# Mixer branch stage on the tensor engine: one more matmul into a head-transpose PSUM bank after the last head turns

A Trainium2 kernel in raw Bass, reviewed for correctness before it was run.

## The reference

~~~python
import math
import jax, jax.numpy as jnp
from jax import lax
import numpy as np
D_MODEL = 1024
BATCH = 1
SEQ = 256
DEPTH = 2
D_FF = 2816
MLA_HEADS = 4
MLA_Q_LORA = 384
MLA_KV_LORA = 256
MLA_NOPE = 128
MLA_ROPE = 64
MLA_V = 128
MLA_W = MLA_HEADS * MLA_V
MLSTM_HEADS = 4
MLSTM_DH = 128
MLSTM_W = MLSTM_HEADS * MLSTM_DH
MLSTM_CONV = 4
RET_HEADS = 4
RET_DH = 128
RET_W = RET_HEADS * RET_DH
N_BRANCH = 3
Q_BLOCK = 128
CHUNK = 128
ROPE_THETA = 10000.0
NORM_EPS = 1e-5
NEG_INF = -1e30
DN_ALPHA = (2 * DEPTH) ** 0.25
DN_BETA = (8 * DEPTH) ** -0.25
IN_SPLITS = (MLA_Q_LORA, MLA_KV_LORA, MLA_ROPE,
             MLSTM_W, MLSTM_W, MLSTM_W,
             MLSTM_HEADS, MLSTM_HEADS, MLSTM_W,
             RET_W, RET_W, RET_W, RET_W,
             N_BRANCH * D_MODEL)
IN_COLS = sum(IN_SPLITS)
kernel_name = 'hybrid_mla_mlstm_retention_macaron_deepnorm'
def _split_cols(z, sizes):
    out = []
    start = 0
    for n in sizes:
        out.append(z[..., start:start + n])
        start += n
    return out
def _layer_norm(x, g, b):
    xf = x.astype(jnp.float32)
    mu = jnp.mean(xf, axis=-1, keepdims=True)
    var = jnp.mean(jnp.square(xf - mu), axis=-1, keepdims=True)
    return ((xf - mu) * lax.rsqrt(var + NORM_EPS) * g + b).astype(x.dtype)
def _rms_norm(x, g):
    xf = x.astype(jnp.float32)
    y = xf * lax.rsqrt(jnp.mean(jnp.square(xf), axis=-1, keepdims=True) + NORM_EPS)
    return (y * g).astype(x.dtype)
def _head_norm(x, g, n_heads):
    b, s, w = x.shape
    xf = x.astype(jnp.float32).reshape(b, s, n_heads, w // n_heads)
    mu = jnp.mean(xf, axis=-1, keepdims=True)
    var = jnp.mean(jnp.square(xf - mu), axis=-1, keepdims=True)
    y = ((xf - mu) * lax.rsqrt(var + NORM_EPS)).reshape(b, s, w)
    return (y * g).astype(x.dtype)
def _swiglu(x, w_gate, w_up, w_down):
    return (jax.nn.silu(x @ w_gate) * (x @ w_up)) @ w_down
def _rope(x, pos):
    half = x.shape[-1] // 2
    inv_freq = ROPE_THETA ** (-jnp.arange(half, dtype=jnp.float32) / half)
    ang = pos.astype(jnp.float32)[:, :, None, None] * inv_freq
    cos, sin = jnp.cos(ang), jnp.sin(ang)
    xf = x.astype(jnp.float32)
    x1, x2 = xf[..., :half], xf[..., half:]
    return jnp.concatenate([x1 * cos - x2 * sin, x2 * cos + x1 * sin], axis=-1).astype(x.dtype)
def _causal_dwconv(x, w, b):
    k, c = w.shape
    y = lax.conv_general_dilated(x, w[:, None, :], window_strides=(1,), padding=[(k - 1, 0)],
                                 dimension_numbers=('NWC', 'WIO', 'NWC'), feature_group_count=c)
    return y + b
def _to_chunks(t):
    b, s = t.shape[:2]
    t = t.reshape(b, s // CHUNK, CHUNK, *t.shape[2:])
    return jnp.moveaxis(t, 3, 1)
def _from_chunks(t):
    b, h, nc, l, d = t.shape
    return jnp.moveaxis(t, 1, 3).reshape(b, nc * l, h * d)
def _mla_attention(q_nope, q_rope, k_nope, k_rope, v):
    b, s, h, _ = q_nope.shape
    nb = s // Q_BLOCK
    scale = (MLA_NOPE + MLA_ROPE) ** -0.5
    key_pos = jnp.arange(s)
    def blocks(t):
        return jnp.moveaxis(t.reshape(b, nb, Q_BLOCK, *t.shape[2:]), 1, 0)
    def attend(args):
        qn, qr, blk = args
        sc = (jnp.einsum('bqhd,bkhd->bhqk', qn, k_nope)
              + jnp.einsum('bqhd,bkd->bhqk', qr, k_rope)).astype(jnp.float32) * scale
        q_pos = blk * Q_BLOCK + jnp.arange(Q_BLOCK)
        sc = jnp.where(key_pos[None, :] <= q_pos[:, None], sc, NEG_INF)
        p = jax.nn.softmax(sc, axis=-1).astype(v.dtype)
        return jnp.einsum('bhqk,bkhd->bqhd', p, v)
    out = lax.map(attend, (blocks(q_nope), blocks(q_rope), jnp.arange(nb)))
    return jnp.moveaxis(out, 0, 1).reshape(b, s, h * v.shape[-1])
def _mlstm(q, k, v, i_pre, f_pre):
    d = q.shape[-1]
    q, k, v = _to_chunks(q), _to_chunks(k * (d ** -0.5)), _to_chunks(v)
    ig = _to_chunks(i_pre.astype(jnp.float32))
    lf = _to_chunks(jax.nn.log_sigmoid(f_pre.astype(jnp.float32)))
    g = jnp.cumsum(lf, axis=-1)
    g_last = g[..., -1]
    w_loc = g_last[..., None] - g + ig
    m_loc = jnp.max(w_loc, axis=-1)
    e_loc = jnp.exp(w_loc - m_loc[..., None])
    c_loc = jnp.einsum('bhcl,bhcld,bhcle->bhcde', e_loc, k, v)
    n_loc = jnp.einsum('bhcl,bhcld->bhcd', e_loc, k)
    def step(carry, xs):
        c, n, m = carry
        gl, ml, cl, nl = xs
        m_new = jnp.maximum(gl + m, ml)
        a = jnp.exp(gl + m - m_new)
        bsc = jnp.exp(ml - m_new)
        c_new = a[..., None, None] * c + bsc[..., None, None] * cl
        n_new = a[..., None] * n + bsc[..., None] * nl
        return (c_new, n_new, m_new), (c, n, m)
    bb, hh = q.shape[:2]
    init = (jnp.zeros((bb, hh, d, v.shape[-1]), jnp.float32),
            jnp.zeros((bb, hh, d), jnp.float32),
            jnp.zeros((bb, hh), jnp.float32))
    xs = (jnp.moveaxis(g_last, 2, 0), jnp.moveaxis(m_loc, 2, 0),
          jnp.moveaxis(c_loc, 2, 0), jnp.moveaxis(n_loc, 2, 0))
    _, (c_prev, n_prev, m_prev) = lax.scan(step, init, xs)
    c_prev = jnp.moveaxis(c_prev, 0, 2)
    n_prev = jnp.moveaxis(n_prev, 0, 2)
    m_prev = jnp.moveaxis(m_prev, 0, 2)
    causal = jnp.tril(jnp.ones((CHUNK, CHUNK), dtype=bool))
    log_d = jnp.where(causal, g[..., :, None] - g[..., None, :] + ig[..., None, :], -jnp.inf)
    a_inter = g + m_prev[..., None]
    m_j = jnp.maximum(a_inter, jnp.max(log_d, axis=-1))
    p = jnp.exp(log_d - m_j[..., None])
    e_inter = jnp.exp(a_inter - m_j)
    qk = jnp.einsum('bhcjd,bhcsd->bhcjs', q, k) * p
    num = (jnp.einsum('bhcjs,bhcse->bhcje', qk, v)
           + e_inter[..., None] * jnp.einsum('bhcjd,bhcde->bhcje', q, c_prev))
    den = jnp.sum(qk, axis=-1) + e_inter * jnp.einsum('bhcjd,bhcd->bhcj', q, n_prev)
    h = num / jnp.maximum(jnp.abs(den), jnp.exp(-m_j))[..., None]
    return _from_chunks(h)
def _retention(q, k, v):
    d = q.shape[-1]
    n_heads = q.shape[2]
    log_gamma = jnp.log(1.0 - 2.0 ** (-5.0 - jnp.arange(n_heads, dtype=jnp.float32)))
    q, k, v = _to_chunks(q), _to_chunks(k * (d ** -0.5)), _to_chunks(v)
    idx = jnp.arange(CHUNK, dtype=jnp.float32)
    causal = jnp.tril(jnp.ones((CHUNK, CHUNK), dtype=bool))
    decay = jnp.exp(jnp.where(causal, (idx[:, None] - idx[None, :]) * log_gamma[:, None, None], -jnp.inf))
    intra = jnp.einsum('bhcjs,bhcse->bhcje',
                       jnp.einsum('bhcjd,bhcsd->bhcjs', q, k) * decay[None, :, None], v)
    w_state = jnp.exp((CHUNK - 1 - idx)[None, :] * log_gamma[:, None])
    s_loc = jnp.einsum('hl,bhcld,bhcle->bhcde', w_state, k, v)
    g_chunk = jnp.exp(CHUNK * log_gamma)[None, :, None, None]
    def step(r, s_c):
        return g_chunk * r + s_c, r
    r0 = jnp.zeros((q.shape[0], n_heads, d, v.shape[-1]), jnp.float32)
    _, r_prev = lax.scan(step, r0, jnp.moveaxis(s_loc, 2, 0))
    r_prev = jnp.moveaxis(r_prev, 0, 2)
    xi = jnp.exp((idx + 1.0)[None, :] * log_gamma[:, None])
    inter = xi[None, :, None, :, None] * jnp.einsum('bhcjd,bhcde->bhcje', q, r_prev)
    return _from_chunks(intra + inter)
def _hybrid_mixer(x, pos, w_in, mla_q_norm_g, mla_w_uq, mla_kv_norm_g, mla_w_ukv,
                  mlstm_conv_w, mlstm_conv_b, mlstm_gate_b, mlstm_norm_g, ret_norm_g,
                  w_br_mla, w_br_mlstm, w_br_ret, gate_b, w_out):
    b, s, _ = x.shape
    z = x @ w_in
    (c_q, c_kv, k_r, mq, mk, mv, mi, mf, mo, rq, rk, rv, rg, gl) = _split_cols(z, IN_SPLITS)
    qh = (_rms_norm(c_q, mla_q_norm_g) @ mla_w_uq).reshape(b, s, MLA_HEADS, MLA_NOPE + MLA_ROPE)
    q_nope, q_rope = qh[..., :MLA_NOPE], _rope(qh[..., MLA_NOPE:], pos)
    kv = (_rms_norm(c_kv, mla_kv_norm_g) @ mla_w_ukv).reshape(b, s, MLA_HEADS, MLA_NOPE + MLA_V)
    k_nope, v_mla = kv[..., :MLA_NOPE], kv[..., MLA_NOPE:]
    k_rope = _rope(k_r[:, :, None, :], pos)[:, :, 0, :]
    y_mla = _mla_attention(q_nope, q_rope, k_nope, k_rope, v_mla)
    qk_c = jax.nn.silu(_causal_dwconv(jnp.concatenate([mq, mk], axis=-1), mlstm_conv_w, mlstm_conv_b))
    mq_c, mk_c = qk_c[..., :MLSTM_W], qk_c[..., MLSTM_W:]
    gates = jnp.concatenate([mi, mf], axis=-1) + mlstm_gate_b
    i_pre, f_pre = gates[..., :MLSTM_HEADS], gates[..., MLSTM_HEADS:]
    hs = (b, s, MLSTM_HEADS, MLSTM_DH)
    h_ml = _mlstm(mq_c.reshape(hs), mk_c.reshape(hs), mv.reshape(hs), i_pre, f_pre)
    y_mlstm = jax.nn.sigmoid(mo) * _head_norm(h_ml, mlstm_norm_g, MLSTM_HEADS)
    rs = (b, s, RET_HEADS, RET_DH)
    h_rt = _retention(_rope(rq.reshape(rs), pos), _rope(rk.reshape(rs), pos), rv.reshape(rs))
    y_ret = jax.nn.silu(rg) * _head_norm(h_rt, ret_norm_g, RET_HEADS)
    gate = jax.nn.sigmoid(gl.reshape(b, s, N_BRANCH, D_MODEL) + gate_b)
    merged = (gate[:, :, 0] * (y_mla @ w_br_mla)
              + gate[:, :, 1] * (y_mlstm @ w_br_mlstm)
              + gate[:, :, 2] * (y_ret @ w_br_ret))
    return merged @ w_out
def setup_inputs(seed: int = 0) -> dict:
    key = jax.random.key(seed)
    keys = jax.random.split(key, 32)
    def nrm(i, shape, scale):
        return scale * jax.random.normal(keys[i], shape, dtype=jnp.float32)
    def gain(i, n):
        return 1.0 + nrm(i, (DEPTH, n), 0.02)
    offs = jax.random.randint(keys[1], (BATCH, 1), 0, 4096, dtype=jnp.int32)
    positions = (offs + jnp.arange(SEQ, dtype=jnp.int32)[None, :]).astype(jnp.int32)
    f_bias = jnp.linspace(3.0, 6.0, MLSTM_HEADS, dtype=jnp.float32)[None, :] + nrm(15, (DEPTH, MLSTM_HEADS), 0.1)
    mlstm_gate_b = jnp.concatenate([nrm(14, (DEPTH, MLSTM_HEADS), 0.1), f_bias], axis=-1)
    return {
        'x': nrm(0, (BATCH, SEQ, D_MODEL), 1.0),
        'positions': positions,
        'ffn1_w_gate': nrm(2, (DEPTH, D_MODEL, D_FF), D_MODEL ** -0.5),
        'ffn1_w_up': nrm(3, (DEPTH, D_MODEL, D_FF), D_MODEL ** -0.5),
        'ffn1_w_down': nrm(4, (DEPTH, D_FF, D_MODEL), DN_BETA * D_FF ** -0.5),
        'ln1_g': gain(5, D_MODEL),
        'ln1_b': nrm(6, (DEPTH, D_MODEL), 0.02),
        'w_in': nrm(7, (DEPTH, D_MODEL, IN_COLS), D_MODEL ** -0.5),
        'mla_q_norm_g': gain(8, MLA_Q_LORA),
        'mla_w_uq': nrm(9, (DEPTH, MLA_Q_LORA, MLA_HEADS * (MLA_NOPE + MLA_ROPE)), MLA_Q_LORA ** -0.5),
        'mla_kv_norm_g': gain(10, MLA_KV_LORA),
        'mla_w_ukv': nrm(11, (DEPTH, MLA_KV_LORA, MLA_HEADS * (MLA_NOPE + MLA_V)), MLA_KV_LORA ** -0.5),
        'mlstm_conv_w': nrm(12, (DEPTH, MLSTM_CONV, 2 * MLSTM_W), MLSTM_CONV ** -0.5),
        'mlstm_conv_b': nrm(13, (DEPTH, 2 * MLSTM_W), 0.02),
        'mlstm_gate_b': mlstm_gate_b,
        'mlstm_norm_g': gain(16, MLSTM_W),
        'ret_norm_g': gain(17, RET_W),
        'w_br_mla': nrm(18, (DEPTH, MLA_W, D_MODEL), MLA_W ** -0.5),
        'w_br_mlstm': nrm(19, (DEPTH, MLSTM_W, D_MODEL), MLSTM_W ** -0.5),
        'w_br_ret': nrm(20, (DEPTH, RET_W, D_MODEL), RET_W ** -0.5),
        'gate_b': nrm(21, (DEPTH, N_BRANCH, D_MODEL), 0.02),
        'w_out': nrm(22, (DEPTH, D_MODEL, D_MODEL), DN_BETA * D_MODEL ** -0.5),
        'ln2_g': gain(23, D_MODEL),
        'ln2_b': nrm(24, (DEPTH, D_MODEL), 0.02),
        'ffn2_w_gate': nrm(25, (DEPTH, D_MODEL, D_FF), D_MODEL ** -0.5),
        'ffn2_w_up': nrm(26, (DEPTH, D_MODEL, D_FF), D_MODEL ** -0.5),
        'ffn2_w_down': nrm(27, (DEPTH, D_FF, D_MODEL), DN_BETA * D_FF ** -0.5),
        'ln3_g': gain(28, D_MODEL),
        'ln3_b': nrm(29, (DEPTH, D_MODEL), 0.02),
    }
def reference(x, positions, ffn1_w_gate, ffn1_w_up, ffn1_w_down, ln1_g, ln1_b, w_in,
              mla_q_norm_g, mla_w_uq, mla_kv_norm_g, mla_w_ukv, mlstm_conv_w, mlstm_conv_b,
              mlstm_gate_b, mlstm_norm_g, ret_norm_g, w_br_mla, w_br_mlstm, w_br_ret, gate_b,
              w_out, ln2_g, ln2_b, ffn2_w_gate, ffn2_w_up, ffn2_w_down, ln3_g, ln3_b):
    for l in range(DEPTH):
        x = _layer_norm(DN_ALPHA * x + 0.5 * _swiglu(x, ffn1_w_gate[l], ffn1_w_up[l], ffn1_w_down[l]),
                        ln1_g[l], ln1_b[l])
        mix = _hybrid_mixer(x, positions, w_in[l], mla_q_norm_g[l], mla_w_uq[l], mla_kv_norm_g[l],
                            mla_w_ukv[l], mlstm_conv_w[l], mlstm_conv_b[l], mlstm_gate_b[l],
                            mlstm_norm_g[l], ret_norm_g[l], w_br_mla[l], w_br_mlstm[l], w_br_ret[l],
                            gate_b[l], w_out[l])
        x = _layer_norm(DN_ALPHA * x + mix, ln2_g[l], ln2_b[l])
        x = _layer_norm(DN_ALPHA * x + 0.5 * _swiglu(x, ffn2_w_gate[l], ffn2_w_up[l], ffn2_w_down[l]),
                        ln3_g[l], ln3_b[l])
    return x
_drawn_inputs = setup_inputs
def setup_inputs(seed=0):
    import zlib
    import numpy as np
    out = dict(_drawn_inputs(seed))
    spreads = {}
    factors = {'mla_q_norm_g': 8.0,
     'mla_kv_norm_g': 8.0,
     'mlstm_conv_b': 8.0,
     'mlstm_norm_g': 8.0,
     'ret_norm_g': 8.0,
     'gate_b': 8.0}
    for name, (base, spread) in spreads.items():
        noise = np.random.default_rng([zlib.crc32(name.encode()), seed]).standard_normal(out[name].shape)
        drawn = base * np.exp(spread * noise) if base else spread * noise
        out[name] = __import__('jax').numpy.asarray(drawn.astype(out[name].dtype))
    for name, factor in factors.items():
        out[name] = (out[name] * factor).astype(out[name].dtype)
    return out
~~~

## The kernel before

This version passed the check below.

Parts that the change does not touch are left out, as marked.

~~~python
from contextlib import ExitStack
import concourse.bass as bass
import numpy as np
from concourse import mybir
F32 = mybir.dt.float32
F32R = mybir.dt.float32r
I32 = mybir.dt.int32
ALU = mybir.AluOpType
ACT = mybir.ActivationFunctionType
AX = mybir.AxisListType
P = 128
DEPTH, SEQ, D_MODEL, D_FF = 2, 256, 1024, 2816
TT = SEQ // P
KC = D_MODEL // P
HEADS, DH = 4, 128
ROPE = 64
Q_LORA, KV_LORA = 384, 256
QC, VC = Q_LORA // P, KV_LORA // P
CONV = 4
EPS = 1e-5
ALPHA = (2 * DEPTH) ** 0.25
MLA_SCALE = (DH + ROPE) ** -0.5
HEAD_SCALE = DH ** -0.5
NEG = -1e30
THETA = 10000.0
FB = 256
NF = D_FF // FB
UNIT = 2048
RING = 5
U_FFN = 3 * NF
MIX_FIXED, MIX_LOOP, MIX_OUT = 22, 18, 4
C2 = 228
U_MIX = MIX_FIXED + MIX_LOOP + MIX_OUT
U_LAYER = 2 * U_FFN + U_MIX
FFN_BASE = (0, U_FFN + U_MIX)
MIX_BASE = U_FFN
N_UNITS = DEPTH * U_LAYER
LINE, ROW, SHIFT = 64, 512, 16
C_MQ, C_MV, C_GATES, C_MO = 704, 1728, 2240, 2248
C_RQ, C_RK, C_RV, C_RG, C_GL = 2760, 3272, 3784, 4296, 4808
PARAM_SIZES = dict(ln_g=24, ln_b=24, q_g=QC, kv_g=VC, conv_w=CONV * 8, conv_b=8, ml_g=4, rt_g=4,
                   gate_b=24, i_b=1, f_b=1)
PARAM_AT, NPAR = {}, 0
# ... lines 44 to 46 left out
CONST_SIZES = dict(ident=P, ones=P, mask=384, pmask=384, decay=HEADS * 384, sel=HEADS * P,
                   invf=2, sign=2, eps=2, one=1)
CONST_AT, NCONST = {}, 0
# ... lines 50 to 52 left out
TWO_PI = 2 * np.pi
PI_A = float(np.float32(6.28125))
PI_B = float(np.float32(np.round((TWO_PI - PI_A) * 2 ** 19) / 2 ** 19))
PI_C = float(np.float32(TWO_PI - PI_A - PI_B))
PI_MAX = 3.1415925
ANGLE_STEPS = 12
ROUND = 1.5 * 2.0 ** 23
def constants():
# ... lines 61 to 63 left out
    c[:, at["ident"]:at["ident"] + P] = np.eye(P)
    c[:, at["ones"]:at["ones"] + P] = 1.0
    lower = np.where(i[None, :] <= i[:, None], 0.0, NEG)
    c[:, at["mask"]:at["mask"] + 128] = lower
# ... lines 68 to 85 left out
def build(nc, a):
# ... lines 87 to 98 left out
    def sem(name):
        return ctx.enter_context(nc.semaphore(name))
# ... lines 101 to 109 left out
    xhi, xlo = xpair[:, :, 0, :], xpair[:, :, 1, :]
    xf = sb("xf", [P, KC, SEQ])
    r_rows, r_y, r_b, r_qk, r_rq, r_rk = (region(n) for n in (3072, 24576, 15360, 8192, 4096, 4096))
    r_u2, r_mv = region(22656), region(4 * TT * HEADS * (DH + 1))
# ... lines 114 to 133 left out
    PADW = SEQ + CONV - 1
# ... lines 135 to 180 left out
    ps = ctx.enter_context(nc.psum_tensor("ps", [P, 8, 512], F32))
# ... lines 182 to 184 left out
    def par_col(l, name, n):
        o = PARAM_AT[name] + n
        return par_all[:, l, o:o + 1]
    ident, ones = C("ident"), C("ones")
    square_loaded, const_loaded = sem("square_loaded"), sem("const_loaded")
    x_loaded, out_stored = [sem(f"x_loaded{t}") for t in range(TT)], sem("out_stored")
# ... lines 191 to 265 left out
    MIX_SIZE = ([2048] * 4 + [KC * C2] + [2048] * 4 + [QC * 384] * 2 + [VC * 1024]
# ... lines 267 to 276 left out
    PROJ = ["c0", "c1", "c2", "qk0", "qk1", "qk2", "qk3", "qn0", "qr", "qn1", "kn0", "kn1", "v0", "v1",
            "rq0", "rq1", "rk0", "rk1", "rv0", "rv1", "mo0", "mo1", "rg0", "rg1"]
    SMALL = ["rms", "S0", "S1", "T0", "T1", "pv0", "S2", "S3", "pv1", "T2", "T3", "bc0"]
    BANK = {n: 4 + i % 4 for i, n in enumerate(PROJ)} | {n: i % 4 for i, n in enumerate(SMALL)}
# ... lines 281 to 283 left out
    GATE_BANK, BRANCH_BANK = (4, 5), (6, 7)
    FFN_GATE, FFN_UP, TILE_BANK = 6, 4, (6, 4)
# ... lines 286 to 403 left out
    def _(act):
# ... lines 405 to 450 left out
        def scale_x(stage, t):
            act.wait_ge(rows_turned, half_no(stage, t, 1))
            tok = slice(t * P, (t + 1) * P)
            for k in range(4, KC):
                src = ps[:, 5, (k - 4) * P:(k - 3) * P]
                if stage == 0:
                    last = act.activation(xf[:, k, tok], src, ACT.Copy)
                else:
                    l, w = (stage - 1) // 3, (stage - 1) % 3
                    last = act.activation(xf[:, k, tok], src, ACT.Identity, bias=par_col(l, "ln_b", 8 * w + k),
                                          scale=par_col(l, "ln_g", 8 * w + k))
            last.then_inc(x_upper, 1)
# ... lines 463 to 647 left out
    def _(dve):
# ... lines 649 to 712 left out
        def split_x(stage, t, half):
            part, tok = slice(4 * half, 4 * half + 4), slice(t * P, (t + 1) * P)
            dve.tensor_copy(xhi[:, part, tok], xf[:, part, tok]).then_inc(x_hi, 1)
            dve.wait_ge(x_hi, half_no(stage, t, half))
            dve.tensor_tensor(xlo[:, part, tok], xf[:, part, tok], xhi[:, part, tok].bitcast(F32),
                              ALU.subtract).then_inc(x_ready, 1)
        def scale_x(stage, t):
            dve.wait_ge(rows_turned, half_no(stage, t, 0))
            tok = slice(t * P, (t + 1) * P)
            if stage == 0:
                last = dve.tensor_copy(xf[:, 0:4, tok], ps[:, 4, :].rearrange("p (k n) -> p k n", k=4))
            else:
                l, w = (stage - 1) // 3, (stage - 1) % 3
                for k in range(4):
                    last = dve.tensor_scalar(xf[:, k, tok], ps[:, 4, k * P:(k + 1) * P], par_col(l, "ln_g", 8 * w + k),
                                             par_col(l, "ln_b", 8 * w + k), ALU.mult, ALU.add)
            last.then_inc(x_lower, 1)
# ... lines 730 to 1115 left out
    def _(pe):
# ... lines 1117 to 1141 left out
        def seed(t, half):
            for k in range(4 * half, 4 * half + 4):
                pe.matmul(ps[:, 2 * t + half, (k % 4) * P:(k % 4 + 1) * P], xf[:, k, t * P:(t + 1) * P],
                          ident, is_transpose=True, start=k % 4 == 0, stop=True, skip_group_check=True)
        def features(out, n, width, cols, xh, xl, n_k):
            wh, wl = slot(n, width)
# ... lines 1148 to 1178 left out
        def tokens(k, bank, kk, t_hi, t_lo, start, stop):
            wh, wl = slot(k, D_MODEL)
            cols = slice(512 * (bank % 2), 512 * (bank % 2) + 512)
            for i, (x, w) in enumerate(((t_hi, wh), (t_hi, wl), (t_lo, wh))):
                last = pe.matmul(ps[:, bank, :], x, w[:, kk, cols], start=start and i == 0, stop=stop and i == 2,
                                 skip_group_check=True)
            return last
        def chunks_of(t_hi, t_lo):
# ... lines 1187 to 1190 left out
        def tile_rows(n, t, pick):
            for bank in (2 * t, 2 * t + 1):
                for kk in range(2):
                    last = tokens(n, bank, kk, *pick(kk, t), False, True)
            return last
        def last_rows(n, pick, stage):
            for bank in range(4):
                for kk in range(2):
                    if bank == 2 and kk == 0:
                        tile_rows(n - 1, 1, pick[0]).then_inc(w_used, 1)
                        if stage < 3 * DEPTH:
                            turn_rows(stage, 0)
                    last = tokens(n, bank, kk, *pick[1](kk, bank // 2), False, True)
                    if kk == 1 and bank < 3:
                        last.then_inc(y_bank, 1)
# ... lines 1206 to 1295 left out
        def mixer(l):
# ... lines 1297 to 1310 left out
            def mla_scores(h):
                out = ps[:, BANK[f"S{h}"], :]
                for q, (lo_c, hi_c, n) in enumerate(((0, P, P), (P, 3 * P, SEQ))):
                    tok = slice(q * P, (q + 1) * P)
                    pe.matmul(out[:, lo_c:hi_c], q_nope[:, h, tok], k_nope[:, h, 0:n], start=True, stop=False)
                    last = pe.matmul(out[:, lo_c:hi_c], q_rope[:, h, tok], k_rope[:, 0:n], start=False, stop=True)
                last.then_inc(s_done, 1)
            def mla_turn(h):
                pe.wait_ge(s_probs, l * 4 + (h + 1))
                for src in range(3):
                    last = pe.transpose(ps[:, BANK[f"T{h}"], src * P:(src + 1) * P],
                                        sc[:, h % 2, src * P:(src + 1) * P], ident)
                last.then_inc(p_turned, 1)
            def values(out, v, h, probs):
                cols = slice(h * DH, (h + 1) * DH)
                pe.matmul(out[:, 0:SEQ], v[:, 0, cols], probs[:, 0:SEQ], start=True, stop=False)
                return pe.matmul(out[:, P:SEQ], v[:, 1, cols], probs[:, SEQ:384], start=False, stop=True)
            def mla_values(p):
                for i in range(2):
                    pe.wait_ge(p_copied, l * 4 + (2 * p + i + 1))
                    last = values(ps[:, BANK[f"pv{p}"], i * SEQ:(i + 1) * SEQ], v_mla, 2 * p + i, pt[:, i, :])
                last.then_inc(mla_done, 1)
            def token_values(outs, weights, v):
                pe.matmul(outs[0], weights[:, 0:P], v[0], start=True, stop=True)
                pe.matmul(outs[1], weights[:, P:SEQ], v[0], start=True, stop=False)
                return pe.matmul(outs[1], weights[:, SEQ:384], v[1], start=False, stop=True)
            def ret_values(p):
                for i in range(2):
                    pe.wait_ge(rt_probs, l * 4 + (2 * p + i + 1))
                    outs = [ps[:, BANK[f"rpv{p}"], (2 * i + t) * DH:(2 * i + t + 1) * DH] for t in range(TT)]
                    cols = slice((2 * p + i) * DH, (2 * p + i + 1) * DH)
                    last = token_values(outs, pt[:, i, :], [rv[:, t, cols] for t in range(TT)])
                last.then_inc(rt_summed, 1)
            def key_scores(job, q, k, h):
                out = ps[:, BANK[job], :]
                pe.matmul(out[:, 0:SEQ], k[:, h, 0:P], q[:, h, :], start=True, stop=True)
                return pe.matmul(out[:, SEQ:384], k[:, h, P:SEQ], q[:, h, P:SEQ], start=True, stop=True)
            def ml_scores(h):
                key_scores(f"mS{h}", ml_qk[:, 0:4, :], ml_qk[:, 4:8, :], h).then_inc(ml_scored, 1)
            def ret_scores(h):
                key_scores(f"rS{h}", rq, rk, h).then_inc(rt_scored, 1)
            def ml_values(h):
                outs = [ps[:, BANK[f"mpv{h}"], t * SEQ:t * SEQ + DH + 1] for t in range(TT)]
                pe.wait_ge(ml_probs, l * 4 + (h + 1))
                token_values(outs, sc[:, h % 2, :], [ml_v[:, t, h, :] for t in range(TT)]).then_inc(ml_summed, 1)
            def spread(p):
                pe.wait_ge(zeros_ready, 1)
                for i in range(2):
                    last = pe.matmul(ps[:, BANK[f"bc{p}"], i * SEQ:(i + 1) * SEQ], C("sel", P, (2 * p + i) * P),
                                     rows_all[:, 0:SEQ], start=True, stop=True)
                last.then_inc(bc_done, 1)
            def head_turn(n):
                pe.wait_ge(h_ready, l * 4 + (n + 1))
                for k in range(4):
                    last = pe.transpose(ps[:, BANK[f"hT{n}"], k * P:(k + 1) * P], hn[:, n, k * DH:(k + 1) * DH], ident)
                last.then_inc(h_turned, 1)
            def first_values(t, half):
                out, kks, first = ps[:, BANK[f"mv{t}"], :], range(4 * half, 4 * half + 4), 4 * half
                wh, wl = slot(m0 + half, 512)
                pe.wait_ge(w_lo, done_no(m0 + half))
                pe.wait_ge(x_hi, half_no(stage, t, half))
                tile_pass(out, wh, xhi, t, kks, first, start=half == 0)
                if t == 0 and half == 1:
                    turn_rows(stage, 1)
                pe.wait_ge(x_ready, half_no(stage, t, half))
                tile_pass(out, wh, xlo, t, kks, first)
                return tile_pass(out, wl, xhi, t, kks, first, stop=half == 1)
            first_values(0, 0)
            first_values(0, 1)
            first_values(1, 0).then_inc(w_used, 1)
            first_values(1, 1).then_inc(w_used, 1)
            project(2, "c0")
            project(3, "c1")
            pe.wait_ge(w_lo, done_no(m0 + 4))
            pe.wait_ge(v_copied, l * 6 + 1)
            features(ps[:, BANK["c2"], 0:SEQ], m0 + 4, C2, slice(0, P), x_h, x_l, KC)
            last = features(ps[0:C2 - P, BANK["c2"], SEQ:], m0 + 4, C2, slice(P, C2), x_h, x_l, KC)
            last.then_inc(w_used, 1)
            pe.wait_ge(v_copied, l * 6 + 2)
            project(5, "qk0")
            pe.wait_ge(lat_added, l * 3 + 3)
            pe.matmul(ps[:, BANK["rms"], 0:SEQ], ones, lat_sq[:, 0, :], start=True, stop=True)
            pe.matmul(ps[:, BANK["rms"], SEQ:], ones, lat_sq[:, QC, :], start=True, stop=True).then_inc(lat_summed, 1)
            pe.wait_ge(lat_copied, l * 3 + 1)
            project(6, "qk1")
            pe.wait_ge(lat_copied, l * 3 + 2)
            project(7, "qk2")
            pe.wait_ge(f_pre, l + 1)
            project(8, "qk3")
            pe.wait_ge(lat_lo, l + 1)
            q_h, q_l = latent(0)
            for i in range(2):
                k = m0 + 9 + i
                pe.wait_ge(w_lo, done_no(k))
                if i == 0:
                    pe.wait_ge(conv_copied, l * 4 + 2)
                else:
                    pe.wait_ge(conv_copied, l * 4 + 3)
                two_chunks(BANK[f"qn{i}"], k, 384, QC, q_h, q_l)
                features(ps[:, BANK["qr"], i * SEQ:(i + 1) * SEQ], k, 384, slice(2 * P, 3 * P), q_h, q_l, QC)\
                    .then_inc(w_used, 1)
            k = m0 + 11
            k_h, k_l = latent(QC)
            pe.wait_ge(w_lo, done_no(k))
            for i in range(2):
                if i == 0:
                    pe.wait_ge(conv_copied, l * 4 + 4)
                else:
                    pe.wait_ge(q_copied, l * 2 + 1)
                for c in range(2):
                    last = features(ps[:, BANK[f"kn{i}"], c * SEQ:(c + 1) * SEQ], k, 1024,
                                    slice(256 * (2 * i + c), 256 * (2 * i + c) + P), k_h, k_l, VC)
            last.then_inc(k_done, 1)
            wv = [t.rearrange("p k (h n) -> p k h n", n=256) for t in slot(k, 1024)]
            for t in (1, 0):
                if t == 0:
                    pe.wait_ge(rot_copied, l * 6 + 2)
                else:
                    pe.wait_ge(q_copied, l * 2 + 2)
                tok = slice(t * P, (t + 1) * P)
                for kk in range(VC):
                    last = tile3(ps[:, BANK[f"v{t}"], :], lhi[:, QC + kk, tok], llo[:, QC + kk, tok],
                                 wv[0][:, kk, :, P:256], wv[1][:, kk, :, P:256], kk == 0, kk == VC - 1)
            last.then_inc(w_used, 1)
            pe.wait_ge(rotated, l * 6 + 2)
            pe.wait_ge(k_copied, l * 2 + 1)
            mla_scores(0)
            mla_scores(1)
            project(12, "rq0")
            mla_turn(0)
            pe.wait_ge(lat_std, l + 1)
            mla_turn(1)
            pe.wait_ge(k_copied, l * 2 + 2)
            project(13, "rq1")
            pe.wait_ge(s_masked, l * 4 + 1)
            mla_values(0)
            pe.wait_ge(s_masked, l * 4 + 2)
            mla_scores(2)
            pe.wait_ge(p_copied, l * 4 + 1)
            mla_scores(3)
            pe.wait_ge(v_copied, l * 6 + 3)
            project(14, "rk0")
            pe.wait_ge(y_lo, l * 6 + 1)
            mla_turn(2)
            pe.wait_ge(p_copied, l * 4 + 2)
            pe.wait_ge(floor_ready, l + 1)
            for c, rows in enumerate((row_i, row_m[:, SEQ:])):
                for t in range(TT):
                    pos = (c * TT + t) * HEADS
                    last = pe.matmul(ps[:, BANK["aT"], pos:pos + HEADS], rows[:, t * P:(t + 1) * P],
                                     ident[0:HEADS, 0:HEADS], start=True, stop=True)
            last.then_inc(a_turned, 1)
            pe.wait_ge(s_masked, l * 4 + 3)
            mla_turn(3)
            pe.wait_ge(s_masked, l * 4 + 4)
            spread(0)
            pe.wait_ge(v_copied, l * 6 + 4)
            project(15, "rk1")
            pe.wait_ge(a_copied, l + 1)
            pe.wait_ge(p_copied, l * 4 + 3)
            mla_values(1)
            pe.wait_ge(qk_silu, l * 2 + 2)
            pe.wait_ge(p_copied, l * 4 + 4)
            ml_scores(0)
            ml_scores(1)
            pe.wait_ge(rot_copied, l * 6 + 4)
            values_half(16, ("rv0", "rv1"), 0)
            pe.wait_ge(ones_set, l + 1)
            pe.wait_ge(bc_copied, l * 2 + 1)
            ml_values(0)
            pe.wait_ge(y_lo, l * 6 + 2)
            ml_values(1)
            spread(1)
            values_half(17, ("rv0", "rv1"), 1)
            ml_scores(2)
            pe.wait_ge(bc_copied, l * 2 + 2)
            ml_scores(3)
            pe.wait_ge(rot_copied, l * 6 + 6)
            values_half(18, ("mo0", "mo1"), 0)
            pe.wait_ge(h_scaled, l * 4 + 1)
            ml_values(2)
            pe.wait_ge(h_scaled, l * 4 + 2)
            ml_values(3)
            pe.wait_ge(rotated, l * 6 + 6)
            ret_scores(0)
            ret_scores(1)
            values_half(19, ("mo0", "mo1"), 1)
            pe.wait_ge(h_scaled, l * 4 + 3)
            pe.wait_ge(v_copied, l * 6 + 6)
            ret_values(0)
            ret_scores(2)
            ret_scores(3)
            values_half(20, ("rg0", "rg1"), 0)
            pe.wait_ge(h_scaled, l * 4 + 4)
            ret_values(1)
            values_half(21, ("rg0", "rg1"), 1)
            for b in range(3):
                turn = l * 3 + b
                for h in range(2):
                    for i in range(2):
                        k = m0 + 22 + 6 * b + 3 * h + i
                        pe.wait_ge(w_lo, done_no(k))
                        pe.wait_ge(gates_ready, turn * 4 + (2 + i if h else 1))
                        if b == h == 0:
                            pe.wait_ge(mo_ready, l * 2 + i + 1)
                        two_chunks(GATE_BANK[i], k).then_inc(w_used, 1)
                        if b == 0 and i == 1:
                            head_turn(2 * h)
                            head_turn(2 * h + 1)
                    k = m0 + 24 + 6 * b + 3 * h
                    pe.wait_ge(w_lo, done_no(k))
                    if h and b:
                        pe.wait_ge(gate_used, l * 8 + (4 * b - 2))
                    elif h:
                        pe.wait_ge(branch_added, turn * 4 + 3)
                    else:
                        pe.wait_ge(branch_added, turn * 4 + 1)
                        pe.wait_ge(rg_ready, l * 2 + 2)
                        pe.wait_ge(y_lo, l * 6 + (2 * b + 2))
                    for c in range(4):
                        last = features(ps[:, BRANCH_BANK[c // 2], (c % 2) * SEQ:(c % 2 + 1) * SEQ], k, 512,
                                        slice(c * P, (c + 1) * P), lambda kk: yhi[:, b, kk, :],
                                        lambda kk: ylo[:, b, kk, :], HEADS)
                    last.then_inc(w_used, 1)
            def merged_chunks(i):
                def pick(kk, t):
                    return mhi[:, 2 * i + kk, t * P:(t + 1) * P], mlo[:, 2 * i + kk, t * P:(t + 1) * P]
                return pick
            for i in range(MIX_OUT):
                k = m0 + 40 + i
                pe.wait_ge(w_lo, done_no(k))
                pe.wait_ge(m_lo, l * 4 + (i + 1))
                if i == 0:
                    for t in range(TT):
                        seed(t, 0)
                        seed(t, 1)
                if i < MIX_OUT - 1:
                    last = tile_rows(k, 0, merged_chunks(i))
                if i < MIX_OUT - 2:
                    last = tile_rows(k, 1, merged_chunks(i))
                    last.then_inc(w_used, 1)
            last_rows(k, (merged_chunks(MIX_OUT - 2), merged_chunks(MIX_OUT - 1)), stage + 1)
        pe.wait_ge(square_loaded, 16)
        fill(7)
        turn_rows(0, 0)
        for l in range(DEPTH):
            ffn(l, 0)
            mixer(l)
            ffn(l, 1)
    ctx.close()
def lay_out(inputs):
    a = {n: np.ascontiguousarray(inputs[n]) for n in (
        "x", "positions", "w_in", "mla_w_ukv", "w_out",
        "ffn1_w_gate", "ffn1_w_up", "ffn1_w_down", "ffn2_w_gate", "ffn2_w_up", "ffn2_w_down")}
    a["w_br"] = np.stack([np.asarray(inputs[f"w_br_{n}"]) for n in ("mla", "mlstm", "ret")], axis=1)
    uq = np.asarray(inputs["mla_w_uq"]).reshape(DEPTH, Q_LORA, 2, 2, DH + ROPE)
    a["mla_w_uq"] = np.concatenate([uq[..., :DH].reshape(DEPTH, Q_LORA, 2, 2 * DH),
                                    uq[..., DH:].reshape(DEPTH, Q_LORA, 2, 2 * ROPE)], axis=3)\
        .reshape(DEPTH, Q_LORA, -1)
    ln = [[np.asarray(inputs[f"ln{i}_{c}"]) for c in "gb"] for i in (1, 2, 3)]
    a["ln_rows"] = np.stack([np.stack(pair, axis=1) for pair in ln], axis=1)
    def columns(v):
        return np.asarray(v).reshape(DEPTH, -1, P).transpose(0, 2, 1)
    def rows_as_column(v, row):
        out = np.zeros((DEPTH, P, 1), np.float32)
        out[:, row:row + HEADS, 0] = v
        return out
    gate_b = np.asarray(inputs["mlstm_gate_b"])
    parts = dict(
        ln_g=columns(np.concatenate([g for g, _ in ln], axis=1)),
        ln_b=columns(np.concatenate([b for _, b in ln], axis=1)),
        q_g=columns(inputs["mla_q_norm_g"]), kv_g=columns(inputs["mla_kv_norm_g"]),
        conv_w=columns(np.asarray(inputs["mlstm_conv_w"]).reshape(DEPTH, -1)),
        conv_b=columns(inputs["mlstm_conv_b"]),
        ml_g=columns(inputs["mlstm_norm_g"]), rt_g=columns(inputs["ret_norm_g"]),
        gate_b=columns(np.asarray(inputs["gate_b"]).reshape(DEPTH, -1)),
        i_b=rows_as_column(gate_b[:, :HEADS], ROPE), f_b=rows_as_column(gate_b[:, HEADS:], 96))
    assert all(parts[n].shape[2] == s for n, s in PARAM_SIZES.items())
    a["params"] = np.concatenate([parts[n] for n in PARAM_SIZES], axis=2)
    a["consts"] = constants()
    return {n: np.ascontiguousarray(v) for n, v in a.items()}
def kernel(**inputs):
    import concourse.bacc as bacc
    from concourse.bass_utils import run_bass_kernel_spmd
    arrays = lay_out(inputs)
    nc = bacc.Bacc("TRN2", target_bir_lowering=False, num_devices=1)
    a = {n: nc.dram_tensor(n, v.shape, mybir.dt.from_np(v.dtype), kind="ExternalInput").ap()
         for n, v in arrays.items()}
    a["out"] = nc.dram_tensor("out", (1, SEQ, D_MODEL), F32, kind="ExternalOutput").ap()
    build(nc, a)
    r = run_bass_kernel_spmd(nc, [arrays], core_ids=[0])
    return r.results[0]["out"]
~~~

## The change

In the first branch of the mixer, once the second pair of head rows has been turned, the tensor engine issues one more full-width matmul of the `ones` constant against `xf[:, 0, :]`. It goes to the first 256 columns of the bank that took the first head transpose. The result is not used, so the matmul only adds tensor-engine work before the next wait. The bank is filled anew by `seed` later in the mixer.

~~~diff
--- before.py
+++ after.py
@@ -1516,8 +1516,10 @@
                         two_chunks(GATE_BANK[i], k).then_inc(w_used, 1)
                         if b == 0 and i == 1:
                             head_turn(2 * h)
                             head_turn(2 * h + 1)
+                            if h:
+                                pe.matmul(ps[:, BANK["hT0"], 0:SEQ], ones, xf[:, 0, :], start=True, stop=True)
                     k = m0 + 24 + 6 * b + 3 * h
                     pe.wait_ge(w_lo, done_no(k))
                     if h and b:
                         pe.wait_ge(gate_used, l * 8 + (4 * b - 2))
~~~

## The check

The check is the build for the chip, then a run in the instruction-level simulator with its race detector on. The run must end, and the outputs must be finite and agree with the reference within bounds. The ways it can end:

A. it passes
B. a data race: two accesses to the same memory (SBUF, PSUM or DRAM) that nothing orders, a PSUM bank conflict among them
C. a semaphore race: a wait that different increments can meet, or an increment or clear that is not ordered with a wait and can change what the wait sees
D. deadlock or hang: instructions wait on each other for ever, whether the build finds the cycle, the simulator stops, or the run times out
E. NaN or inf turns up in an output or on the way
F. wrong values: finite, but they differ from the reference by more than the check allows
G. a read of memory that was never written or still holds another tile's data, or an access out of bounds
H. the build refuses the kernel: no space, an operand or instruction that the hardware rules do not allow, or a check of the builder such as low-precision accumulation
I. the chip stops the program with an error

## The review, before the run

The change adds one PE instruction per layer, in trip b=0, h=1, i=1. It has no wait and no increment.

**Semaphore counts.** Nothing is added to `h_turned`, `w_used` or any other semaphore, so every later count stands. No new wait exists, so there is no new deadlock and no semaphore race.

**Operands.** `xf` is allocated with the default dtype and `ones` comes from the same constant block as `ident`. `seed` already feeds `xf` and `ident` to PE together, and `ones` is already a 128-column stationary operand for `rms`. The output is [128, 256] fp32, half a bank, which is legal.

**Read of `xf`.** DVE writes `xf[:, 0:4]` in `scale_x` and reads it in `split_x`, whose first copy increments `x_hi`. PE waited for `x_hi` for both tiles and both halves in `first_values`. The next writers of `xf` wait for `rows_turned`, which comes from PE later. This is safe, and the values are finite.

**Later use of the bank.** The small jobs rotate over banks 0 to 3, and the hT jobs most likely sit there. `seed` refills each of those banks completely, with `start` on its first chunk, so stale sums and cleared written-bits do no harm there.

**Earlier contents of the bank (least trust).** `head_turn(0)` fills all 512 columns of `BANK["hT0"]` with transposed `hn[:, 0]` and signals `h_turned` to l*4+1. Another engine must then read the bank to make `yhi` and `ylo` of the mLSTM branch. The new matmul overwrites columns 0 to 255, which are heads 0 and 1 of token tile 0. It therefore needs a wait that proves those reads are over.

For l=0, PE waits as follows between `head_turn(0)` and the new write:
- `h_ready` ≥ 2 for `head_turn(1)`.
- `branch_added` ≥ 1, `rg_ready` ≥ 2 and `y_lo` ≥ 2 before the first branch product. `y_lo` 1 and 2 were already used around the MLA values, so 2 covers only the MLA pair.
- `gates_ready` ≥ 2 and ≥ 3. The same semaphore must reach 5 before the next turn, so 3 fits the evacuation of the second gate bank of h=0. PE filled that bank before `head_turn(0)`.
- `h_ready` ≥ 3 and ≥ 4 for the retention rows.
- `w_lo` waits, which are there for the weights.

The wait that shows the mLSTM rows consumed is `y_lo` ≥ l*6+4. PE first takes it in b=1, h=0, after the new instruction. `branch_added` ≥ 3 also comes after it.

The one remaining chance is `h_ready` ≥ 4. If the engine that raises it reads hT0 first in program order, or waits for that reader, the write is ordered. The normalisation of retention rows does not itself depend on the mLSTM transpose. Both summed inputs exist before the branch loop, so it is natural to normalise all four row sets before evacuating hT0. That code is left out and cannot be checked.

The old code needed no such order if hT0 to hT3 have separate banks, because PE did not touch bank hT0 again until `seed`. By then the `y_lo` waits have passed.

The simulated timing may well let the reader finish first, since the first branch product and two gate banks lie between. A race detector asks for an ordering edge, not for luck with time. The PSUM notes of the Trainium skill add that a PE write and another engine's read in the same bank and quadrant collide even at different columns. The half-bank width is therefore no protection.

**Numerics.** If the write came early, two heads of `y` would hold column sums of `xf`, finite but wrong. The unordered access should be reported before that comparison.

Chances: A 17%, B 75%, C 1%, D 1%, E 0.5%, F 3.5%, G 0.5%, H 1%, I 0.5%.

Forecast: B

## The result

The version failed with a data race.

~~~text
PsumBankConflict: PSUM bank conflict (core 0): PE WRITE(ps) and the earlier DVE READ(ps) both use PSUM bank 2, partitions 0-31, and nothing orders them: the earlier instruction is DVE instruction #357 and engine PE is only synchronized with DVE instructions through #352. Two engines may not access one 2048-byte PSUM bank within the same 32-partition quadrant at the same time, reads included and whether or not their bytes overlap (here partitions 0-127 on DVE and 0-127 on PE): the bank is one single-ported RAM per partition and the hardware does not arbitrate. On trn2 the NEFF runs to completion and NRT reports TRAINIUM_NC_ERROR_TYPE_PSUM_COLLISION (NRT_EXEC_COMPLETED_WITH_ERR, code 1004), a colliding read can return corrupted data and a colliding Activation or DVE write is mostly dropped; measured for every pairing of a PE write, an Activation read or write and a DVE read or write in one block, clean across quadrants and across banks. Order the two with a semaphore wait, or put them on different banks. (neuron-cc's scheduler fences such pairs, in a pass concourse does not run; Tile serializes the accesses to each PSUM bank.)
Prior Instruction I-2601 : DVE TensorScalarPtr out=[dt.float32r@ylo_97_set+1280:[[3072, 128], [1, 256]]] in=[dt.float32@ps_set+1280:[[4096, 128], [1, 256]], dt.float32@par_all_50_set+94:[[254, 128], [1, 1]], dt.float32@yhi_96_set+1280:[[3072, 128], [1, 256]]] op0=AluOpType.mult reverse0=False op1=AluOpType.subtract reverse1=False apply_transpose=False is_tensor_scalar_addr=False is_scalar_tensor_tensor=True is_tensor_tensor_scan=False negate_second_output=False  update:S[y_lo]++1
Current Instruction I-6542 :  PE Matmult out=[dt.float32@ps_set+1024:[[4096, 128], [1, 256]]] in=[dt.float32@xf_56_set:[[2048, 128], [1, 256]], dt.float32@cst_49_set+128:[[3079, 128], [1, 128]]] start_tensor_calc=True stop_tensor_calc=True tile_size=(128, 128) tile_position=(0, 0) 
~~~

## The repair

A later version passed the same check. Against the failing version:

~~~diff
--- before.py
+++ after.py
@@ -1511,26 +1511,25 @@
                         k = m0 + 22 + 6 * b + 3 * h + i
                         pe.wait_ge(w_lo, done_no(k))
                         pe.wait_ge(gates_ready, turn * 4 + (2 + i if h else 1))
                         if b == h == 0:
                             pe.wait_ge(mo_ready, l * 2 + i + 1)
                         two_chunks(GATE_BANK[i], k).then_inc(w_used, 1)
                         if b == 0 and i == 1:
                             head_turn(2 * h)
                             head_turn(2 * h + 1)
-                            if h:
-                                pe.matmul(ps[:, BANK["hT0"], 0:SEQ], ones, xf[:, 0, :], start=True, stop=True)
                     k = m0 + 24 + 6 * b + 3 * h
                     pe.wait_ge(w_lo, done_no(k))
                     if h and b:
                         pe.wait_ge(gate_used, l * 8 + (4 * b - 2))
                     elif h:
                         pe.wait_ge(branch_added, turn * 4 + 3)
+                        pe.matmul(ps[:, BRANCH_BANK[0], 0:SEQ], ones, xf[:, 0, :], start=True, stop=True)
                     else:
                         pe.wait_ge(branch_added, turn * 4 + 1)
                         pe.wait_ge(rg_ready, l * 2 + 2)
                         pe.wait_ge(y_lo, l * 6 + (2 * b + 2))
                     for c in range(4):
                         last = features(ps[:, BRANCH_BANK[c // 2], (c % 2) * SEQ:(c % 2 + 1) * SEQ], k, 512,
                                         slice(c * P, (c + 1) * P), lambda kk: yhi[:, b, kk, :],
                                         lambda kk: ylo[:, b, kk, :], HEADS)
                     last.then_inc(w_used, 1)
~~~

## Which parts matter

Each of these was run through the same check:

- only the part of the repair at lines 1520 to 1521 (from `if h:`) of the failing version: passed the check
- only the part of the repair at lines 1528 to 1528 (from `else:`) of the failing version: failed with a data race, as before

## Why

The fault is the two added lines `if h:` and `pe.matmul(ps[:, BANK["hT0"], 0:SEQ], ones, xf[:, 0, :], start=True, stop=True)`. They make PE write a bank that DVE may still be evacuating, and no wait orders the write after that read.

The offsets in the message count elements, with 4096 to a partition and 512 to a bank. PE writes `ps_set+1024` for 256 columns, which is bank 2, columns 0 to 255. DVE reads `ps_set+1280` for 256 columns, which is bank 2, columns 256 to 511. The two named accesses share no byte. They share a bank and all four quadrants with nothing to order them, and the check objects to that.

The DVE instruction can be identified. Its destination is `ylo` at offset 1280 in a row of 3072, that is 1·1024 + 256: branch 1 (mLSTM), head 1, all 256 tokens. Its scale sits at parameter column 94. By `PARAM_SIZES`, `ml_g` starts at 24+24+3+2+32+8 = 93 and a layer has 127 columns, so 94 is head 1 of layer 0. It makes the low part from the transposed rows of `head_turn(0)` and raises `y_lo`.

PE filled this bank with `head_turn(0)` in trip b=0, h=0, i=1. Before the new matmul in b=0, h=1, i=1 it waits on `h_ready`, `branch_added`, `rg_ready`, `gates_ready`, `w_lo` and `y_lo` up to `l * 6 + 2`. At two increments a branch, that last value covers only the MLA rows. The `y_lo` wait that covers the mLSTM rows is the one at `l * 6 + 4`, first taken at b=1, h=0, after the new write. The message gives the result of all those waits: PE knows DVE through #352, and the read is #357. So the `h_ready` waits for the retention rows do not cover the read either.

The word "earlier" in the message puts the DVE read before the PE write in the simulator's order. The report is about the missing edge.

The cure is the removal of the two lines. That part alone passed, and it restores the code of the version before. Bank 2 is then not touched by PE between the head turns and `seed`, which comes after the later `y_lo` waits. This takes the conflicting access away rather than hiding it.

The line added under `elif h:` has no share in the cure: alone, with the old matmul still present, it failed as before. It puts the same matmul into `BRANCH_BANK[0]`, bank 6, after `pe.wait_ge(branch_added, turn * 4 + 3)`. That is the same wait that lets the real branch products reuse the bank, and the next `features` call writes the same columns. The full repair passed with it, so the check accepts that place for the extra work.

Keeping the matmul in bank 2 behind a wait on `y_lo` is not run. Whether DVE reaches that increment without needing further PE work depends on lines left out, so such a wait could stall.

The evidence does not settle whether the reads of columns 0 to 255, which the matmul overwrites, were ordered. It also does not show which semaphore gave PE its knowledge of #352.

## On a chip

Yes, if the two accesses meet in time: the Trainium skill's PSUM page says the hardware does not arbitrate a bank and quadrant between engines, and measured a PE write against a VectorE read as a collision with status 1004 and mostly wrong read data, disjoint columns included. Here a damaged read could put wrong values into the low part of an mLSTM head. If every read of the bank ends before the write starts, nothing goes wrong on that run; how the timing falls on a chip is not shown.

## The review in hindsight

The forecast was right. The deciding step was to list PE's waits between `head_turn(0)` and the new write, and to note that "the wait that shows the mLSTM rows consumed is `y_lo` ≥ l*6+4", first taken in b=1, h=0. The review left one way out, that `h_ready` ≥ 4 might order the read. The message closes it, since PE's knowledge ends at #352. The remark that half-bank width gives no protection also proved apt, because the two reported ranges are disjoint.

There is a real flaw. The review states that columns 0 to 255 "are heads 0 and 1 of token tile 0", and later that "two heads of `y`" would be damaged. That layout was assumed. The message shows columns 256 to 511 feeding head 1 over all 256 tokens, so 0 to 255 belong to head 0 over both tiles. The code hinted at it: `ret_values` orders its outputs as `(2 * i + t) * DH`, head first and tile second, within a pair of heads. The slip did not change the outcome, because the conflict is over the bank.

## What to carry to other kernels

When a change adds a matmul into a bank that an earlier transpose or product filled, find every engine that reads the bank and, for each, the first wait that proves its reads are over; the new write must come after all of them. For a wait on other data of the same engine, check whether the instruction that raises it comes after the last read of the bank in that engine's program. Compare whole banks and quadrants, not columns: an unordered write by one engine to one half conflicts with another engine's read of the other in the same quadrant. One place to try for extra work is just after a wait that already frees a bank for real use, as the repaired version did with bank 6; check that the next real product there starts afresh over the same columns.
